# A change to a kernel

A Trainium2 kernel in raw Bass. Each change is traced through the code before it is run; then its result is given, and at the end why.

## The inputs

From the reference program:

~~~python
D_MODEL = 1024
BATCH = 1
SEQ = 512
DEPTH = 1
DEC_BATCH = 8
DEC_SEQ = 1
PAST_LEN = 4096
PAGE_SIZE = 128
D_MIX = D_MODEL
C_CONV = D_MIX // 2
C_SSM = D_MIX - C_CONV
CONV_WIDTH = 31
SSM_GROUP = 16
SSM_GROUPS = C_SSM // SSM_GROUP
SSM_STATE = 64
PEER_HEADS = 8
N_KEYS = 128
N_EXPERTS = N_KEYS * N_KEYS
PEER_TOPK = 16
D_KEY = 128
PEER_BLOCK = 128
EPS = 1e-6
DT_MIN = 1e-3
DT_MAX = 1e-1
kernel_name = "hybrid_conv_s5_peer_adaln_step"
~~~

The reference program's inputs, by name, type and shape:

~~~text
x_prompt: float32 [1, 512, 1024]
x_sample: float32 [8, 1, 1024]
state_conv: float32 [1, 8, 30, 512]
state_ssm_re: float32 [1, 8, 32, 64]
state_ssm_im: float32 [1, 8, 32, 64]
c_prompt: float32 [1, 1024]
c_sample: float32 [8, 1024]
norm1_g: float32 [1, 1024]
norm2_g: float32 [1, 1024]
w_ada: float32 [1, 1024, 6144]
b_ada: float32 [1, 6144]
w_in: float32 [1, 1024, 1536]
conv_w: float32 [1, 31, 512]
conv_b: float32 [1, 512]
conv_ln_g: float32 [1, 512]
conv_ln_b: float32 [1, 512]
ssm_lambda_re: float32 [1, 32, 64]
ssm_lambda_im: float32 [1, 32, 64]
ssm_log_dt: float32 [1, 32]
ssm_b_re: float32 [1, 32, 64, 16]
ssm_b_im: float32 [1, 32, 64, 16]
ssm_c_re: float32 [1, 32, 16, 64]
ssm_c_im: float32 [1, 32, 16, 64]
ssm_d: float32 [1, 512]
ssm_w_glu: float32 [1, 512, 512]
w_out: float32 [1, 1024, 1024]
peer_w_q: float32 [1, 1024, 1024]
peer_keys: float32 [1, 8, 2, 128, 64]
peer_u: float32 [1, 16384, 1024]
peer_v: float32 [1, 16384, 1024]
final_norm_g: float32 [1024]
w_ada_final: float32 [1024, 2048]
b_ada_final: float32 [2048]
~~~

## The kernel

This version passes the check below. Parts that the changes do not touch are left out, as marked.

~~~python
from contextlib import ExitStack
import concourse.bass as bass
from concourse import mybir
F32 = mybir.dt.float32
F32R = mybir.dt.float32r
U32 = mybir.dt.uint32
I32 = mybir.dt.int32
ALU = mybir.AluOpType
ACT = mybir.ActivationFunctionType
AX = mybir.AxisListType
P = 128
D = 1024
KD = D // P
TP, TS = 512, 8
T = TP + TS
L = 8
NC = TP // L
HALVES = ((0, TP // 2), (TP // 2, T))
CC = 512
CT = CC // P
CW = 31
SG, SQ, SN = 32, 16, 64
ST = SG * SN // P
HEADS, NK, TOPK, DK = 8, 128, 16, 64
# ... lines 25 to 27 left out
TILES = ((0, 128), (128, 256), (256, 384), (384, 452), (452, 520))
NTT = len(TILES)
EPS = 1e-6
NRAW = 4
RAW = 1024
JB = 8
NB = NK // JB
# ... lines 35 to 38 left out
NG = T - ND
NGT = 4
NGG = NG // NGT
NGA = GT // NGT
# ... lines 43 to 45 left out
GATE0 = 38
GATE1 = GATE0 + 74
GCH = 119
# ... lines 49 to 54 stand in the diff
SH1, SC1, G1, SH2, SC2, G2, SHF, SCF = (8 * i for i in range(8))
INV2PI = 0.15915494309189535
TWO_PI_HI = 6.28125
# ... lines 58 to 63 left out
NEG = -3.0e38
PAIR = 16
def ada(pair, first, last):
# ... lines 67 to 82 stand in the diff
NSP = len(SPLIT)
FSP = {_kind: [STREAM[_n][0] for _n in SPLIT].index(_kind) for _kind in ("in", "out", "q")}
assert NSP % 2 == 0
assert NPRE % NRAW == 0
FIRST = {}
for _n, (_kind, _f) in enumerate(STREAM):
    FIRST.setdefault(_kind, _n)
def after(eng, sem, value):
    if isinstance(value, int) and value <= 0:
        return
    eng.wait_ge(sem, value)
def build(nc, dr, out):
    with ExitStack() as base:
        def sb(stack, name, shape, dt=F32):
            return stack.enter_context(nc.sbuf_tensor(name, shape, dt))
        def sem(name):
            return base.enter_context(nc.semaphore(name))
        hd = nc.dram_tensor("act_spill", [NK, P, T], F32, kind="Internal").ap()
        gpd = nc.dram_tensor("gate_spill", [NB, P, NGS, JB * GBLK], F32, kind="Internal").ap()
        vrd = nc.dram_tensor("v_rows", [P * NK, D], F32, kind="Internal").ap()
        ud = nc.dram_tensor("u_shuffle", [SG, SQ, L, NC], F32, kind="Internal").ap()
# ... lines 104 to 107 left out
        bada = sb(base, "bada_sb", [P, NMOD])
        ngain = sb(base, "ngain_sb", [P, 3, KD])
# ... lines 110 to 112 left out
        rstd = sb(base, "rstd", [P, T])
# ... lines 114 to 118 left out
        ps = base.enter_context(nc.psum_tensor("ps", [P, 8, 512], F32))
        with ExitStack() as s5:
            with ExitStack() as lo_:
                h1lo = sb(lo_, "h1_lo", [P, KD, T], F32R)
                mixlo = sb(lo_, "mixin_lo", [P, KD, T], F32R)
            h1 = sb(s5, "h1", [P, KD, T])
            mixin = sb(s5, "mixin", [P, KD, T])
            uT = sb(s5, "uT", [P, CT, T])
            FO = sb(s5, "FO", [P, 2, ST, L, SQ])
            with ExitStack() as sp_:
                hlm = sb(sp_, "hlm", [P, 2, 2, RAW], F32R)
                rhi = sb(sp_, "rows_hi", [P, KD, T], F32R)
            ET = sb(s5, "ET", [P, 2, ST, P])
            Tm = sb(s5, "Tm", [P, SG, P])
            sb(s5, "rows_hi_end", [P, 64])
            cv = sb(s5, "conv_out", [P, CT, T])
            U = sb(s5, "U", [P, SG, NC + 2 * TS])
            S = sb(s5, "S", [P, 2, ST, NC + TS])
            ssp = sb(s5, "ssp", [P, 2, ST])
            hc = sb(s5, "hc", [P, CT, CW - 1 + TP])
            stc = sb(s5, "stc_sb", [P, CT, TS, CW])
            cw = sb(s5, "cw_sb", [P, CT, CW])
            cvec = sb(s5, "cvec_sb", [P, 4, CT])
            cT = sb(s5, "cT_sb", [P, KD, 1 + TS])
            par = sb(s5, "par_sb", [P, 3, ST])
            bm = sb(s5, "bm_sb", [P, 2, ST, SQ])
            cm = sb(s5, "cm_sb", [P, 2, ST, SQ])
            h0 = sb(s5, "h0_sb", [P, 2, ST, TS])
# ... lines 147 to 170 left out
        with ExitStack() as tk:
            hl = sb(tk, "hl", [P, 2, 2, RAW], F32R)
# ... lines 173 to 179 left out
            with ExitStack() as tp:
# ... lines 181 to 205 left out
                sc = sb(tp, "sc", [P, NTT, 2 * HEADS, NK])
# ... lines 207 to 219 left out
        s_small = sem("small_inputs_loaded")
# ... lines 221 to 230 left out
        s_rstd = sem("rstd_ready")
# ... lines 232 to 237 left out
        s_win = sem("input_projection_ready")
# ... lines 239 to 265 left out
        s_cn = sem("conv_normed")
        s_hcm = sem("conv_rows_ready")
        s_h1s = sem("h1_samples_split_hi")
        s_h1l = sem("h1_split_lo")
        s_rh = sem("rows_split_hi")
        s_rl = sem("rows_split_lo")
        s_mix = sem("mix_product_ready")
        s_x1 = sem("residual_updated")
        s_xs = sem("samples_gated_product")
        s_keys = sem("keys_loaded")
# ... lines 276 to 281 stand in the diff
        s_exi = sem("softmax_exponents_in")
        s_exo = sem("softmax_exponents_out")
        s_selp = sem("selection_transposed")
# ... lines 285 to 287 left out
        s_hi = sem("weight_tile_hi")
        s_lo = sem("weight_tile_lo")
# ... lines 290 to 298 left out
        s_w = sem("weighted_activation")
        s_wh = sem("weighted_activation_hi")
        s_wl = sem("weighted_activation_lo")
# ... lines 302 to 308 stand in the diff
        s_io = sem("iota_in_psum")
        s_go = sem("gathered_rows_copied")
        s_got = sem("gathered_rows_transposed")
# ... lines 312 to 316 left out
        for kind, _ in STREAM:
# ... lines 318 to 320 left out
            else:
                USED.append(({"ada": s_mod, "glu": s_glu}[kind], counted[kind]))
# ... lines 323 to 347 left out
        def size(t):
            return TILES[t][1] - TILES[t][0]
# ... lines 350 to 352 left out
        def natural(rows):
            return rows.rearrange("p (c i) -> p i c", i=L)
        SQ_BEFORE = {"rms1": 0, "conv": KD, "rms2": KD + CT, "final": 2 * KD + CT}
        SQU_BEFORE = {"rms1": 0, "conv": KD - 1, "rms2": KD + CT - 2, "final": 2 * KD + CT - 3}
        STAT = {"rms1": 1, "mean": 2, "conv": 3, "rms2": 4, "final": 5}
        RSTD = {"rms1": 1, "conv": 2, "rms2": 3, "final": 4}
        APPLY = {"rms1": 0, "rms2": 1, "final": 2}
        @block.sync
        def _(sp):
            def load(n):
                kind, f = STREAM[n]
                if n >= NRAW:
                    sp.wait_ge(*USED[n - NRAW])
                w = 512 if kind == "glu" else RAW
                sp.dma_start(raw[:, n % NRAW, 0:w], dr["w_" + kind][f]).then_inc(s_raw[n % NRAW], 16)
# ... lines 368 to 373 stand in the diff
                load(n)
                if n == FIRST["q"] + 1:
                    sp.wait_ge(s_Y, CT)
                    sp.dma_start(keys[:], dr["keys"]).then_inc(s_keys, 16)
            for m in range(NRAW):
                sp.wait_ge(*USED[NPRE - NRAW + m])
                sp.dma_start(raw[:, m, :], dr["u"][m]).then_inc(s_raw[m], 16)
            def peer_tile(n):
                sp.dma_start(raw[:, n % NRAW, :], dr["u"][n] if n < NK else dr["v"][n - NK])\
                    .then_inc(s_raw[n % NRAW], 16)
            def v_rows(n):
                b, q = divmod(n, KD)
                dst = vrd.rearrange("(i n) d -> i n d", n=NK)[:, b * JB:(b + 1) * JB, q * P:(q + 1) * P]
                sp.dma_start(dst, dr["v"][n].rearrange("p (j d) -> p j d", d=P)).then_inc(s_vrow, 16)
            def load_gates(b):
                sp.dma_start(GBP[b % 2][:, :, :, :].rearrange("p k j t -> p (k j t)"),
                             gpd[b].rearrange("p k n -> p (k n)")).then_inc(s_gl[b % 2], 16)
            def load_act(j):
                sp.dma_start(hring[:, j % 4, :], hd[j][:, 0:ND]).then_inc(s_hl[j % 4], 16)
            stored = 0
            for m in range(NK):
                sp.wait_ge(s_wlo, 2 * (m + 1))
                peer_tile(m + NRAW)
                sp.wait_ge(s_act, NTT + m + 1)
                sp.dma_start(hd[m], actr[:, m % HR, :]).then_inc(s_hst[m % HR], 16)
                for n in range(9 * m // 8, min(9 * (m + 1) // 8, NK)):
                    v_rows(n)
                while GBLK * (stored + 1) <= tokens_before(m):
                    sp.wait_ge(s_gev, SELC + GPB * (stored + 1))
# ... lines 403 to 406 left out
                if m == PRE:
                    for i in range(HR):
                        sp.wait_ge(s_hst[i], 16 * (m // HR))
                    for i in range(2):
                        sp.wait_ge(s_gst[i], 16 * ((NGS + 1 - i) // 2))
                    for j in range(4):
                        load_act(j)
                if m == PRE + 1:
                    load_gates(0)
                if m == PRE + 2:
                    load_gates(1)
                for j in H_AT.get(m - PRE, ()):
                    sp.wait_ge(s_w, j - 3)
                    load_act(j)
            for i in range(HR):
                sp.wait_ge(s_hst[i], 16 * NK // HR)
            for mm in range(NK):
                n = NK + mm
                if n + NRAW < 2 * NK:
                    lows_ready(sp, n, 2)
                    peer_tile(n + NRAW)
                if mm + 12 < NK:
# ... lines 429 to 437 stand in the diff
                sp.dma_start(out["y"][:, k], yo[:, k, :]).then_inc(s_out, 16)
            sp.wait_ge(s_out, 16 * KD)
        @block.gpsimd
        def _(pool):
# ... lines 442 to 449 left out
            pool.memset(XR[:, :, L:2 * L - 1, :], 0.0)
            pool.memset(XI[:, :, L:2 * L - 1, :], 0.0)
            pool.memset(Cbd[:], 0.0)
            pool.memset(U[:, :, NC:NC + 2 * TS], 0.0)
# ... lines 454 to 458 left out
            def split_lo(k, ring):
                pool.wait_ge(s_hi, k + 1)
                pool.tensor_tensor(ring[:, k % 2, 1, :], raw[:, SPLIT[k] % NRAW, :], ring[:, k % 2, 0, :].bitcast(F32),
                                   ALU.subtract).then_inc(s_lo, 1)
            def load_chunk_rows(i):
# ... lines 464 to 467 left out
                else:
                    dst, src = U[P - SQ:P, :, NC + TS:NC + 2 * TS], usd
                pool.dma_start(dst, src.rearrange("g q c -> q g c")).then_inc(s_ul, 16)
            for t in range(CT):
                pool.wait_ge(s_uev, t + 1)
                pool.dma_start(ud.rearrange("(t g) q i c -> t (g q) (i c)", t=CT)[t], uT[:, t, 0:TP]).then_inc(s_ush, 16)
                pool.dma_start(usd.rearrange("(t g) q s -> t (g q) s", t=CT)[t], uT[:, t, TP:T]).then_inc(s_ush, 16)
            pool.wait_ge(s_ush, 16 * 2 * CT)
            pool.wait_ge(s_const, 1)
            for i in range(L + 2):
                load_chunk_rows(i)
            pool.wait_ge(s_hc, CT)
            pool.dma_start(out["conv_p"], hc[:, :, TP:TP + CW - 1]).then_inc(s_os, 16)
            for c in range(CT):
                pool.dma_start(out["conv_s"][:, c], stc[:, c, :, 1:CW]).then_inc(s_os, 16)
# ... lines 483 to 485 left out
            for k in range(2, KD):
                split_lo(FSP["out"] + k, hlm)
            def low_half(n, half):
                c = slice(512 * half, 512 * half + 512)
                pool.wait_ge(s_whi, 2 * n + half + 1)
# ... lines 491 to 502 stand in the diff
                    after(pool, s_vd, g - VG + 1)
                pool.indirect_dma_start(vring[:, g % VG, c, :], None, vrd,
                                        bass.IndirectOffsetOnAxis(ap=idv[:, tok:tok + 1], axis=0))\
                    .then_inc(s_gv[g % VG], 16)
            for k in range(FSP["q"], NSP):
                split_lo(k, hl)
# ... lines 509 to 515 left out
            for i in range(HR):
                pool.wait_ge(s_hst[i], 16 * NK // HR)
            gather_acts(0)
# ... lines 519 to 535 stand in the diff
            act.wait_ge(s_trig_in, 1)
            act.activation(K[:, 12:14, :], K[:, 10:12, :], ACT.Sin).then_inc(s_trig, 1)
            def modulation_rows(pair):
                act.wait_ge(s_mod, PAIR * (pair + 1))
                after(act, s_adt, pair)
                act.activation(adaR[:], ps[:, 6, :], ACT.Copy).then_inc(s_ade, 1)
            def split_hi(k, ring):
                n_ = SPLIT[k] if k < NSP else NPRE + k - NSP
                act.wait_ge(s_raw[n_ % NRAW], 16 * (n_ // NRAW + 1))
                act.activation(ring[:, k % 2, 0, :], raw[:, n_ % NRAW, :], ACT.Copy).then_inc(s_hi, 1)
# ... lines 546 to 550 left out
            def root(norm):
                act.wait_ge(s_rec, RSTD[norm])
                act.activation(rstd[:], rstd[:], ACT.Sqrt).then_inc(s_rstd, 1)
            def shifts(norm, dst, first):
                for k in range(KD):
                    act.wait_ge(s_hs, APPLY[norm] * (KD + 1) + k + 2)
                    act.activation(dst[:, k, 0:TP], dst[:, k, 0:TP], ACT.Identity,
                                   bias=mods[:, first + k, 0:1]).then_inc(s_h, 1)
# ... lines 559 to 561 left out
            modulation_rows(0)
            act.wait_ge(s_hs, 1)
            act.activation(rhi[:, :, TP:T], h1[:, :, TP:T], ACT.Copy).then_inc(s_h1s, 1)
            for k in range(KD):
                act.wait_ge(s_hs, k + 2)
                act.activation(rhi[:, k, 0:TP], h1[:, k, 0:TP], ACT.Identity,
                               bias=mods[:, SH1 + k, 0:1]).then_inc(s_h, 1)
                if k in (2, 5):
                    split_hi(FSP["in"] + k // 3, hlm)
            for t in range(CT):
                act.wait_ge(s_win, t + 1)
                split_hi(FSP["in"] + t + 2, hlm)
                for h, (a, b) in enumerate(HALVES):
                    last = act.activation(uT[:, t, a:b], ps[:, in_bank(t) + h, 0:b - a], ACT.Copy)
                last.then_inc(s_uev, 1)
            for t in range(CT):
                for w in (CT + 2 * t, CT + 2 * t + 1):
                    act.wait_ge(s_win, w + 1)
                    if w + 2 < 3 * CT:
                        split_hi(FSP["in"] + w + 2, hlm)
                after(act, s_hc, t)
# ... lines 583 to 590 stand in the diff
                if e < 4:
                    dst, src = Kt[:, e, :], src[:, 0:MQ]
                elif e < 12:
                    dst = ET[:, (e - 4) // 4, 4 * (e % 4):4 * (e % 4) + 4, :].rearrange("p t n -> p (t n)")
                else:
                    n4, ih = divmod(e - 12, 2)
                    dst = Tm[:, 8 * n4:8 * n4 + 8, 64 * ih:64 * ih + 64].rearrange("p g (i q) -> p i g q", q=SQ)
                    src = src.rearrange("p (i g q) -> p i g q", i=4, g=8)
                act.activation(dst, src, ACT.Copy).then_inc(s_prepe, 1)
            act.wait_ge(s_V, 1)
            for a in range(2):
                for b in range(3):
# ... lines 603 to 608 stand in the diff
                act.activation(Ysb[:, b].rearrange("p i (g h q) -> p g h i q", h=2, q=SQ)[:, :, g2],
                               ps[0:NC + TS, 4 * g2 + b, :].rearrange("p (g i q) -> p g i q", g=4, i=L),
                               ACT.Copy).then_inc(s_Ye, 1)
            def gelu_y(t):
                act.wait_ge(s_yt, t + 1)
                for h in range(2):
                    act.activation(yT[:, t, h * 256:(h + 1) * 256].rearrange("p (i c) -> p i c", i=4),
                                   ps[:, 4 * h + t, 0:4 * (NC + TS)].rearrange("p (i c) -> p i c", i=4)[:, :, 0:NC],
                                   ACT.Gelu_apprx_tanh)
                act.activation(yT[:, t, TP:T], ps[:, t, NC:NC + TS], ACT.Gelu_apprx_tanh).then_inc(s_z, 1)
# ... lines 619 to 623 left out
            gelu_y(CT - 1)
            for t in range(CT):
                act.wait_ge(s_glu, t + 1)
# ... lines 627 to 647 stand in the diff
                    split_hi(FSP["out"] + k + 2, hlm)
                act.wait_ge(s_x1, k + 1)
# ... lines 650 to 659 stand in the diff
            for k in range(KD):
                act.wait_ge(s_hs, KD + 1 + k + 2)
                act.activation(h2[:, 0, k, 0:TP], h2f[:, k, 0:TP], ACT.Identity,
                               bias=mods[:, SH2 + k, 0:1]).then_inc(s_h, 1)
            def peer_hi(n, half):
# ... lines 665 to 669 left out
                act.activation(hl[:, n % 2, 0, c], raw[:, n % NRAW, c], ACT.Copy).then_inc(s_whi, 1)
            modulation_rows(3)
            for k in range(KD):
                act.wait_ge(s_q, k + 1)
                if k + 2 < KD:
                    split_hi(FSP["q"] + k + 2, hl)
                else:
                    peer_hi(k + 2 - KD, 0)
                    peer_hi(k + 2 - KD, 1)
                for h, (a, b) in enumerate(HALVES):
                    last = act.activation(qT[:, k, a:b], ps[:, 2 * (k % 2) + h, 0:b - a], ACT.Copy)
# ... lines 681 to 687 stand in the diff
                last.then_inc(s_act, 1)
            def final_squares(q):
                act.wait_ge(s_x1, NK + q + 1)
# ... lines 691 to 693 left out
            def activation(m):
                act.wait_ge(s_ph, 2 * (m + 1))
                after(act, s_hst[m % HR], 16 * (m // HR))
                for h, (a, b) in enumerate(HALVES):
                    last = act.activation(actr[:, m % HR, a:b], ps[:, 2 * (m % 2) + h, 0:b - a], ACT.Gelu_apprx_tanh)
                last.then_inc(s_act, 1)
            def exponents(first, last, done):
                act.wait_ge(s_exi, done)
                n = size(first)
                act.activation(selv[0:n, first:last, 2, :], expo[0:n, first:last, :], ACT.Exp).then_inc(s_exo, 1)
            def gate_copy(g):
                step, i = divmod(g, GPB)
# ... lines 706 to 708 left out
                act.activation(stage[:, step % 2, :, 4 * i:4 * i + 4].rearrange("p j t -> p t j"),
                               ps[:, 4 + g % 2, :].rearrange("p (t j) -> p t j", t=4), ACT.Copy).then_inc(s_gev, 1)
            def weighted_hi(j):
                act.wait_ge(s_w, j + 1)
                if j % JB == 0 and j >= JB:
                    act.wait_ge(s_ph, 2 * (NK + JB * (j // JB - 1)))
                act.activation(WHL[j // JB % 2][:, 0, j % JB, :], wf[:, j % 2, :], ACT.Copy).then_inc(s_wh, 1)
            copied = 0
            for m in range(NK):
# ... lines 718 to 728 left out
                if m == GATE0 - 1:
                    act.wait_ge(s_selp, 1)
                    for kind in range(3):
                        act.activation(selT[:, kind, 0:ND], ps[:, 4 + kind, 0:ND], ACT.Copy).then_inc(s_gev, 1)
                if m == GCH - 3:
                    exponents(TPD, NTT, 2)
                if m == GCH - 1:
                    act.wait_ge(s_selp, 2)
                    act.activation(selT[:, :, ND:T], ps[:, 4:7, 0:NG], ACT.Copy).then_inc(s_gev, 1)
                for j in W_AT.get(m - PRE, ()):
                    weighted_hi(j)
            for mm in range(NK):
# ... lines 741 to 745 left out
                if mm in SET_END:
# ... lines 747 to 749 left out
                    act.activation(gout[:], ps[:, b:b + 2, :].rearrange("p a n -> p (a n)"), ACT.Copy).then_inc(s_go, 1)
# ... lines 751 to 756 left out
        def _(dve):
# ... lines 758 to 786 left out
            dve.wait_ge(s_small, 16 * NSMALL)
# ... lines 788 to 842 left out
            def split_lo(k):
                dve.wait_ge(s_hi, k + 1)
                dve.tensor_tensor(hlm[:, k % 2, 1, :], raw[:, SPLIT[k] % NRAW, :], hlm[:, k % 2, 0, :].bitcast(F32),
                                  ALU.subtract).then_inc(s_lo, 1)
# ... lines 847 to 851 left out
            def modulations(pair):
                dve.wait_ge(s_adt, pair + 1)
                cols = ps[:, 7, :].rearrange("p (j g s) -> p g j s", j=4, g=4)[:, :, :, 0:1 + TS]
                f0 = PAIR * pair
                dve.tensor_tensor(mods[:, f0:f0 + PAIR, :].rearrange("p (g j) s -> p g j s", g=4), cols,
                                  bada[:, f0:f0 + PAIR].rearrange("p (g j o) -> p g j o", g=4, o=1).broadcast_to(
                                      [P, 4, 4, 1 + TS]), ALU.add).then_inc(s_mods, 1)
                dve.wait_ge(s_mods, pair + 1)
# ... lines 860 to 862 left out
            def reciprocals(norm, width):
                dve.wait_ge(s_stat, STAT[norm])
                for h, (a, b) in enumerate(HALVES):
                    last = dve.tensor_scalar(rstd[:, a:b], ps[:, 4 + h, 0:b - a], 1.0 / width, EPS, ALU.mult, ALU.add)
                link(last)
                dve.reciprocal(rstd[:], rstd[:]).then_inc(s_rec, 1)
            def variance(norm, width):
                reciprocals(norm, width)
                dve.wait_ge(s_rstd, RSTD[norm])
# ... lines 872 to 882 left out
            for g2 in range(2):
                rows = slice(64 * g2, 64 * g2 + 64)
                dve.tensor_copy(Cbd[rows, 0, :, g2, :], cm[rows, 0])
                dve.tensor_scalar(Cbd[rows, 1, :, g2, :], cm[rows, 1], -1.0, None, ALU.mult).then_inc(s_Xr, 1)
# ... lines 887 to 891 left out
            dve.wait_ge(s_rstd, RSTD["rms1"])
# ... lines 893 to 899 left out
            for q in range(KD):
                dve.wait_ge(s_h, q + 1)
                dve.scalar_tensor_tensor(h1lo[:, q, 0:TP], h1[:, q, 0:TP], mods[:, SH1 + q, 0:1],
                                         rhi[:, q, 0:TP].bitcast(F32), ALU.add, ALU.subtract).then_inc(s_h1l, 1)
# ... lines 904 to 907 left out
            dve.tensor_tensor(XI[:, :, 0:L, :], XI[:, :, 0:L, :], xt, ALU.add).then_inc(s_Xr, 1)
# ... lines 909 to 916 left out
            def conv_rows(t):
                dve.wait_ge(s_win, CT + 2 * t + 2)
# ... lines 919 to 928 left out
            def conv_taps(count, tiles):
                for _ in range(count):
                    t = min(tiles, key=lambda u: taps[u])
                    w = taps[t]
                    if w == CW:
                        return
                    if w == 0:
                        dve.wait_ge(s_hc, t + 1)
                        ins = dve.tensor_scalar(cv[:, t, 0:TP], hc[:, t, 0:TP], cw[:, t, 0:1], cvec[:, 0, t:t + 1],
                                                ALU.mult, ALU.add)
                    else:
                        dve.wait_ge(s_cv, tapped_at[t])
                        ins = dve.scalar_tensor_tensor(cv[:, t, 0:TP], hc[:, t, w:w + TP], cw[:, t, w:w + 1], cv[:, t, 0:TP],
                                                       ALU.mult, ALU.add)
                    ins.then_inc(s_cv, 1)
                    taps[t] += 1
                    tapped_at[t] = sum(taps)
            conv_rows(0)
            conv_taps(4, (0,))
            split_lo(FSP["in"] + 8)
            conv_taps(6, (0,))
            split_lo(FSP["in"] + 9)
            conv_rows(1)
            conv_taps(4, (0, 1))
            split_lo(FSP["in"] + 10)
            conv_taps(6, (0, 1))
            split_lo(FSP["in"] + 11)
# ... lines 956 to 962 stand in the diff
            dve.wait_ge(s_prepe, 4)
# ... lines 964 to 969 stand in the diff
            dve.wait_ge(s_hc, CT)
            for t in range(CT):
                last = dve.tensor_tensor(prod[:, t], stc[:, t],
                                         cw[:, t, :].rearrange("p (o w) -> p o w", o=1).broadcast_to([P, TS, CW]), ALU.mult)
            link(last)
            link(dve.tensor_reduce(cv[:, :, TP:T], prod, AX.X, ALU.add))
            link(dve.tensor_tensor(cv[:, :, TP:T], cv[:, :, TP:T],
                                   cvec[:, 0, :].rearrange("p (t o) -> p t o", o=1).broadcast_to([P, CT, TS]), ALU.add))
            dve.memset(R[:, 0, :, 0:1], 1.0)
            link(dve.memset(R[:, 1, :, 0:1], 0.0))
            for i in range(6):
# ... lines 981 to 986 stand in the diff
            tt(wt[:], vi, R[:, 1], ALU.mult)
            tt(W2[:, 0], W2[:, 0], wt[:], ALU.add)
# ... lines 989 to 991 left out
            link(dve.tensor_copy(wt[:], per_state(MAG8, NC)))
            link(dve.memset(wt[:, :, 0:1], 0.0))
# ... lines 994 to 999 stand in the diff
            tt(ssp[:, 0, :], V[:, 0, :, NC - 1], wt[:, :, NC - 1], ALU.subtract)
            dve.tensor_tensor(V[:, 1, :, 0:NC], W2[:, 0], R[:, 1], ALU.mult)
            tt(wt[:], W2[:, 1], R[:, 0], ALU.mult)
            tt(S[:, 1, :, 1:NC], V[:, 1, :, 0:NC - 1], wt[:, :, 0:NC - 1], ALU.add)
            dve.tensor_tensor(ssp[:, 1, :], V[:, 1, :, NC - 1], wt[:, :, NC - 1], ALU.add)
            dve.tensor_copy(S[:, :, :, NC:NC + TS], h0[:]).then_inc(s_S, 1)
            conv_taps(CT * CW, tuple(range(CT)))
# ... lines 1007 to 1029 stand in the diff
            dve.tensor_tensor(ssn[:], ssn[:], V[:, :, :, NC + TS:NC + 2 * TS], ALU.add).then_inc(s_S, 1)
            def residual(f, first_gate, done):
                q, gate, bank = x[:, f, :], mods[:, first_gate + f, :], 2 * (f % 2)
# ... lines 1033 to 1038 left out
                dve.tensor_tensor(q[:, TP:T], q[:, TP:T], smalls[:, f, :], ALU.add).then_inc(s_x1, 1)
# ... lines 1040 to 1042 left out
            modulations(2)
            gain(1, SC2)
            variance("rms2", D)
# ... lines 1046 to 1048 left out
            dve.tensor_tensor(h2[:, 1, :, TP:T], h2f[:, :, TP:T], h2[:, 0, :, TP:T].bitcast(F32), ALU.subtract)\
                .then_inc(s_h2l, 1)
            for q in range(KD):
                dve.wait_ge(s_h, KD + q + 1)
                dve.scalar_tensor_tensor(h2[:, 1, q, 0:TP], h2f[:, q, 0:TP], mods[:, SH2 + q, 0:1],
                                         h2[:, 0, q, 0:TP].bitcast(F32), ALU.add, ALU.subtract).then_inc(s_h2l, 1)
# ... lines 1055 to 1065 stand in the diff
                c = slice(NGT * g, NGT * (g + 1))
                dve.tensor_tensor(Wd[:, g % 2, :, g % NGA], ga[:, c], selT[:, 2, ND + NGT * g:ND + NGT * (g + 1)],
                                  ALU.mult).then_inc(s_wd, 1)
            def select(t, passed):
                nt = size(t)
# ... lines 1071 to 1077 left out
                for h in range(HEADS):
                    for s in range(2):
                        top16(v16[A, h, s, :], i16[A, h, s, :], sc[A, t, 2 * h + s, :], NK)
# ... lines 1081 to 1164 left out
            def weigh(j):
# ... lines 1166 to 1170 left out
                dve.tensor_tensor(wf[:, j % 2, :].rearrange("p (k t) -> p k t", t=GBLK),
                                  hring[:, j % 4, :].rearrange("p (k t) -> p k t", t=GBLK),
                                  GBP[b % 2][:, :, jj, :], ALU.mult).then_inc(s_w, 1)
# ... lines 1174 to 1229 left out
        def _(pe):
            def tile(n_):
                pe.wait_ge(s_raw[n_ % NRAW], 16 * (n_ // NRAW + 1))
            def modulation_rows(pair, first, last_):
                for q in range(first, last_):
                    if q == 0:
                        after(pe, s_mods, pair)
                    for c in range(2):
                        n_ = STREAM.index(("ada", PAIR * pair + KD * c + q))
                        tile(n_)
                        for h in range(2):
                            g = 32 * (2 * c + h)
                            last = pe.matmul(ps[g:g + 32, 6, :], sil[:, q, :], raw[:, n_ % NRAW, h * 512:(h + 1) * 512],
                                             start=q == 0, stop=q == KD - 1)
                        last.then_inc(s_mod, 1)
            def modulation_columns(pair):
                pe.wait_ge(s_ade, pair + 1)
                for j in range(4):
                    last = pe.transpose(ps[:, 7, j * P:(j + 1) * P], adaR[:, j * P:(j + 1) * P], ident[:])
                last.then_inc(s_adt, 1)
# ... lines 1250 to 1255 left out
            def split_dense(kind, ring, rows, taken, sem_, then=lambda t: None):
                for t in range(3 * CT if kind == "in" else KD):
                    k = FSP[kind] + t
                    pe.wait_ge(s_lo, k + 1)
                    if kind == "in":
                        if 3 <= t < 7:
                            pe.wait_ge(s_uev, t - 2)
                        elif t >= 7:
                            pe.wait_ge(s_hc, (t - 5) // 2)
                    elif t >= 2:
                        pe.wait_ge(taken, t - 1)
                    if kind == "out" and t >= 3:
                        sum_squares("rms2", t - 3)
                    bank = in_bank(t) if kind == "in" else 2 * (t % 2)
                    for i, q in enumerate(K_ORDER[kind]):
                        if kind == "out" and t == 0 and (i == 0 or i >= CT):
                            pe.wait_ge(s_rl, max(1, i - CT + 2))
                        if kind != "out" and t == 0:
                            pe.wait_ge(s_h1l if kind == "in" else s_h2l, i + 2)
                        for w, r in PASSES:
                            for h, (a, b) in enumerate(HALVES):
                                last = pe.matmul(ps[:, bank + h, 0:b - a], ring[:, k % 2, w, q * P:(q + 1) * P],
                                                 rows[r][:, q, a:b], start=i == 0 and (w, r) == (0, 0),
                                                 stop=i == KD - 1 and (w, r) == (1, 0))
                    last.then_inc(sem_, 1)
                    then(t)
# ... lines 1282 to 1294 left out
            pe.wait_ge(s_sil, 1)
            modulation_rows(0, 0, KD // 2)
            pe.wait_ge(s_const, 1)
# ... lines 1298 to 1309 stand in the diff
            for e in range(20):
                if e >= 2:
                    pe.wait_ge(s_prepe, e - 1)
# ... lines 1313 to 1319 left out
                elif e < 12:
                    for j in range(4):
                        last = pe.transpose(ps[:, bank, j * P:(j + 1) * P],
                                            X[(e - 4) // 4][:, 4 * (e % 4) + j, 0:L, :].rearrange("p m q -> p (m q)"), ident[:])
                else:
                    n4, ih = divmod(e - 12, 2)
                    pe.wait_ge(s_dg, n4 + 1)
                    for j in range(4):
# ... lines 1328 to 1333 stand in the diff
            for t in range(ST):
                for g in range(2):
                    for a in range(2):
                        c = (t % 6) * (NC + 2 * TS)
# ... lines 1338 to 1350 stand in the diff
                pe.wait_ge(s_Ye, 2 * t + 2)
                for i in range(L):
                    n = NC + TS if i == 0 else NC
                    c = (i % 4) * (NC + TS)
                    last = pe.transpose(ps[:, 4 * (i // 4) + t, c:c + n], Ysb[0:n, t, i, :], ident[0:n, 0:n])
                last.then_inc(s_yt, 1)
            for t in range(ST):
                for a in range(2):
                    for g in range(2):
                        rows = slice(64 * g, 64 * g + 64)
                        last = pe.matmul(chunk_out(t, g), S[rows, a, t], FO[rows, a, t].rearrange("p i q -> p (i q)"),
# ... lines 1362 to 1368 left out
            for w in range(CT):
# ... lines 1370 to 1373 left out
                for q in range(CT):
                    if w == 0 and q >= 2:
                        pe.wait_ge(s_z, q + 1)
                    for h, (a, b) in enumerate(HALVES):
# ... lines 1378 to 1392 stand in the diff
                sum_squares("rms2", q)
            modulation_rows(3, 0, KD)
            split_dense("q", hl, (h2[:, 0], h2[:, 1]), s_qe, s_q)
            modulation_columns(3)
            pe.wait_ge(s_keys, 16)
            pe.wait_ge(s_qe, KD)
            pe.wait_ge(s_mods, 4)
# ... lines 1400 to 1405 stand in the diff
                        rows = slice(DK * part, DK * part + DK)
                        last = pe.matmul(ps[0:b - a, 4 * (1 - t % 2) + 2 * part + h // 4, (h % 4) * NK:(h % 4 + 1) * NK],
                                         qT[rows, h, a:b], keys[rows, h, :], start=True, stop=True)
                last.then_inc(s_sc, 1)
            def chosen_d():
                pe.wait_ge(s_top, 1)
                pe.wait_ge(s_act, NTT)
# ... lines 1413 to 1417 left out
            def chosen_g():
                pe.wait_ge(s_top, 2)
                pe.wait_ge(s_gev, SELC + GPB * NGS)
                for kind in range(3):
                    for t in range(TPD, NTT):
# ... lines 1423 to 1426 left out
            def row_sums(g):
                pe.wait_ge(s_wd, g + 1)
                s, j = divmod(g, NGA)
                pe.wait_ge(s_gv[g % VG], 16 * NGT * (g // VG + 1))
                for half in range(2):
                    for c in range(NGT):
                        last = pe.matmul(ps[32 * c:32 * c + 32, acc_bank(s) + half, :], Wd[:, g % 2, c, :],
                                         vring[:, g % VG, c, 512 * half:512 * half + 512], start=j == 0, stop=j == NGA - 1)
                last.then_inc(s_vd, 1)
            def token(tok):
                g, i = divmod(tok, 4)
# ... lines 1438 to 1442 left out
            def first_product(m):
                pe.wait_ge(s_act, NTT + m - 1)
                for q in range(KD):
                    if q % 4 == 0:
                        pe.wait_ge(s_wlo, 2 * m + q // 4 + 1)
                    for w, r in PASSES:
                        for h, (a, b) in enumerate(HALVES):
                            last = pe.matmul(ps[:, 2 * (m % 2) + h, 0:b - a], hl[:, m % 2, w, q * P:(q + 1) * P],
                                             h2[:, r, q, a:b], start=q == 0 and (w, r) == (0, 0),
                                             stop=q == KD - 1 and (w, r) == (1, 0))
                    if q % 4 == 3:
# ... lines 1454 to 1459 stand in the diff
                    chosen_d()
                if m == GCH - 1:
                    chosen_g()
            pe.wait_ge(s_act, NTT + NK)
            for mm in range(NK):
                b, q = divmod(mm, KD)
                if q == 0:
                    pe.wait_ge(s_wl, JB * (b + 1))
                after(pe, s_x1, KD + mm - 1 if mm >= 2 else 0)
                if b == NB - 1 and q >= 3:
                    sum_squares("final", q - 3)
                for j in range(KD):
                    if j % 4 == 0:
                        lows_ready(pe, NK + mm, j // 4 + 1)
                    for w, r in PASSES:
                        last = pe.matmul(ps[:, mm % 2, 0:ND], hl[:, mm % 2, w, j * P:(j + 1) * P], WHL[b % 2][:, r, j, :],
# ... lines 1476 to 1527 left out
def kernel(**inputs):
# ... lines 1529 to 1534 left out
    dr = {n: nc.dram_tensor(f"in_{n}", a.shape, F32, kind="ExternalInput").ap() for n, a in arrays.items()}
# ... lines 1536 to 1546 left out
~~~

## The check

Each version is built for the chip and then run in the instruction-level simulator with its race detector on. The run must end, and the outputs must be finite and agree with the reference within bounds. A version can fail by a data race, a semaphore race, a deadlock, NaN or inf, wrong values, a read of memory that it has not written, or a refusal by the build. The simulator fills memory that was never written with NaN and refuses most reads of bytes that still belong to an earlier tile.

## Change 1, to the kernel above

~~~diff
--- before.py
+++ after.py
@@ -49,6 +49,7 @@
 PRE = 120
 VR0 = 4
 VG = 2
+GA = 4
 HR = 2
 NSMALL = 12
 NMOD = 64
@@ -67,16 +68,12 @@
     return [("ada", PAIR * pair + KD * c + q) for q in range(first, last) for c in range(2)]
 def tiles_of(kind, *indices):
     return [(kind, f) for f in indices]
-STREAM = (ada(0, 0, KD) + tiles_of("in", 8, 9)
-          + ada(1, 0, 2) + tiles_of("in", 10, 11)
-          + ada(1, 2, 4) + tiles_of("in", 0, 4)
-          + ada(1, 4, 6) + tiles_of("in", 1, 5)
-          + ada(1, 6, 8) + tiles_of("in", 2, 6, 3, 7)
+STREAM = (ada(0, 0, KD) + tiles_of("in", 8, 9, 10, 11, 0, 4, 1, 5, 2, 6, 3, 7)
+          + ada(1, 0, KD)
           + tiles_of("glu", 0, 1, 2, 3)
-          + tiles_of("out", 0, 1) + ada(2, 0, 5)
-          + tiles_of("out", 2, 3) + ada(2, 5, 8)
-          + tiles_of("out", 4, 5, 6, 7)
-          + tiles_of("q", 0, 1) + ada(3, 0, 8)
+          + ada(2, 0, 6) + tiles_of("out", 0, 1)
+          + ada(2, 6, KD) + tiles_of("out", 2, 3, 4, 5, 6, 7)
+          + tiles_of("q", 0, 1) + ada(3, 0, KD)
           + tiles_of("q", 2, 3, 4, 5, 6, 7))
 NPRE = len(STREAM)
 SPLIT = [_n for _n, (_kind, _) in enumerate(STREAM) if _kind in ("in", "out", "q")]
@@ -276,6 +273,7 @@
         s_q = sem("query_product_ready")
         s_qe = sem("queries_copied")
         s_sc = sem("scores_ready")
+        s_scd = sem("scores_half_copied")
         s_h2s = sem("h2_split_hi")
         s_h2l = sem("h2_split_lo")
         s_top = sem("selection_ready")
@@ -302,7 +300,7 @@
         s_vlo = sem("v_half_tile_lo")
         s_vrow = sem("v_rows_laid_out")
         s_idx = sem("row_indices_ready")
-        s_ga = [sem(f"activations_gathered_{i}") for i in range(VG)]
+        s_ga = [sem(f"activations_gathered_{i}") for i in range(GA)]
         s_gv = [sem(f"v_rows_gathered_{i}") for i in range(VG)]
         s_wd = sem("row_weights_ready")
         s_vd = sem("v_rows_summed")
@@ -368,6 +366,11 @@
             sp.dma_start(cT[:], dr["cT"]).then_inc(s_c, 16)
             for n in range(NRAW):
                 load(n)
+            for name, t in (("par", par[:]), ("bm", bm[:]), ("cm", cm[:]), ("h0", h0[:]),
+                            ("cw", cw[:]), ("cvec", cvec[:]), ("bada", bada[:]), ("ngain", ngain[:])):
+                sp.dma_start(t, dr[name]).then_inc(s_small, 16)
+            for c in range(CT):
+                sp.dma_start(stc[:, c, :, 0:CW - 1], dr["stc"][:, c]).then_inc(s_small, 16)
             for k in range(KD):
                 sp.dma_start(x[:, k, :], dr["x"][:, k]).then_inc(s_xl, 16)
             for n in range(NRAW, NPRE):
@@ -429,9 +432,12 @@
                     sp.wait_ge(s_w, mm + JB + 1)
                     load_act(mm + 12)
                 b = mm // JB
-                if mm % JB == JB - 1 and b + 2 < NB:
+                if mm == 0:
+                    sp.wait_ge(s_w, JB)
+                    load_gates(2)
+                if mm % JB == JB - 1 and b + 3 < NB:
                     sp.wait_ge(s_w, JB * (b + 2))
-                    load_gates(b + 2)
+                    load_gates(b + 3)
             sp.wait_ge(s_hs, 3 * (KD + 1))
             for k in range(KD):
                 sp.wait_ge(s_h, 2 * KD + k + 1)
@@ -491,12 +497,12 @@
                 pool.tensor_tensor(hl[:, n % 2, 1, c], raw[:, n % NRAW, c], hl[:, n % 2, 0, c].bitcast(F32),
                                    ALU.subtract).then_inc(s_wlo, 1)
             def gather_acts(g):
-                after(pool, s_wd, g - VG + 1)
+                after(pool, s_wd, g - GA + 1)
                 for c in range(NGT):
                     tok = g * NGT + c
                     pool.indirect_dma_start(ga[:, tok:tok + 1], None, hd.rearrange("n p (t o) -> (n p t) o", o=1),
                                             bass.IndirectOffsetOnAxis(ap=ida[:, tok:tok + 1], axis=0))\
-                        .then_inc(s_ga[g % VG], 16)
+                        .then_inc(s_ga[g % GA], 16)
             def gather_v(g, c):
                 tok = g * NGT + c
                 if c == 0:
@@ -519,17 +525,14 @@
             pool.wait_ge(s_vrow, 16 * NK)
             for c in range(NGT):
                 gather_v(0, c)
+            gather_acts(1)
             for g in range(1, NGG):
-                gather_acts(g)
+                if g + 1 < NGG:
+                    gather_acts(g + 1)
                 for c in range(NGT):
                     gather_v(g, c)
         @block.scalar
         def _(act):
-            for name, t in (("par", par[:]), ("bm", bm[:]), ("cm", cm[:]), ("h0", h0[:]),
-                            ("cw", cw[:]), ("cvec", cvec[:]), ("bada", bada[:]), ("ngain", ngain[:])):
-                act.dma_start(t, dr[name]).then_inc(s_small, 16)
-            for c in range(CT):
-                act.dma_start(stc[:, c, :, 0:CW - 1], dr["stc"][:, c]).then_inc(s_small, 16)
             act.wait_ge(s_c, 16)
             act.wait_ge(s_silz, 1)
             act.activation(sil[:, :, 0:1 + TS], cT[:], ACT.Silu).then_inc(s_sil, 1)
@@ -583,8 +586,6 @@
                 for h, (a, b) in enumerate(HALVES):
                     last = act.activation(sq[:, 0, a:b], ps[:, in_bank(CT + 2 * t + 1) + h, 0:b - a], ACT.Sigmoid)
                 last.then_inc(s_sig, 1)
-                if t == 2:
-                    modulation_rows(1)
             for e in range(20):
                 act.wait_ge(s_prep, e + 1)
                 src = ps[:, 4 + e % 2, :]
@@ -603,6 +604,7 @@
                     t0, t1 = 6 * b, min(6 * b + 6, ST)
                     act.activation(V[:, a, t0:t1, :].rearrange("p t c -> p (t c)"),
                                    ps[:, 3 * a + b, 0:(t1 - t0) * (NC + 2 * TS)], ACT.Copy).then_inc(s_Ve, 1)
+            modulation_rows(1)
             def chunk_outputs(e):
                 b, g2 = divmod(e, 2)
                 act.wait_ge(s_Y, b + 1)
@@ -627,21 +629,17 @@
                 for h, (a, b) in enumerate(HALVES):
                     last = act.activation(uT[:, t, a:b], ps[:, 2 * (t % 2) + h, 0:b - a], ACT.Sigmoid)
                 last.then_inc(s_gsig, 1)
-            split_hi(FSP["out"], hlm)
-            split_hi(FSP["out"] + 1, hlm)
             act.wait_ge(s_hsm, CT)
             act.activation(rhi[:, CT:KD, :], mixin[:, CT:KD, :], ACT.Copy).then_inc(s_rh, 1)
             act.wait_ge(s_cvd, 1)
             squares("conv", cv, CT)
+            split_hi(FSP["out"], hlm)
+            split_hi(FSP["out"] + 1, hlm)
             root("conv")
             for t in range(CT):
                 act.wait_ge(s_cn, t + 1)
-                act.activation(mixin[:, t, 0:TP].rearrange("p (i c) -> p i c", i=L), natural(cv[:, t, 0:TP]), ACT.Silu,
-                               scale=cvec[:, 1, t:t + 1], bias=cvec[:, 2, t:t + 1])
-                act.activation(mixin[:, t, TP:T], cv[:, t, TP:T], ACT.Silu,
+                act.activation(mixin[:, t, :], mixin[:, t, :], ACT.Silu,
                                scale=cvec[:, 1, t:t + 1], bias=cvec[:, 2, t:t + 1]).then_inc(s_hcm, 1)
-                act.wait_ge(s_hcm, t + 1)
-                act.activation(rhi[:, t, :], mixin[:, t, :], ACT.Copy).then_inc(s_rh, 1)
             for k in range(KD):
                 if k + 2 < KD:
                     act.wait_ge(s_mix, k + 1)
@@ -650,10 +648,10 @@
                 if k >= 2:
                     act.wait_ge(s_squ, SQU_BEFORE["rms2"] + k - 1)
                 act.activation(sq[:, k % 2, :], x[:, k, :], ACT.Square).then_inc(s_sq, 1)
-                if k == 5:
+                if k == 3:
                     modulation_rows(2)
-            split_hi(FSP["q"], hl)
-            split_hi(FSP["q"] + 1, hl)
+                if k in (4, 5):
+                    split_hi(FSP["q"] + k - 4, hl)
             root("rms2")
             act.wait_ge(s_hs, KD + 1 + 1)
             act.activation(h2[:, 0, :, TP:T], h2f[:, :, TP:T], ACT.Copy).then_inc(s_h2s, 1)
@@ -681,7 +679,7 @@
                 last.then_inc(s_qe, 1)
             for t in range(NTT):
                 act.wait_ge(s_sc, t + 1)
-                for q in range(4):
+                for q in range(2):
                     part, h4 = divmod(q, 2)
                     last = act.activation(sc[0:size(t), t, 8 * h4 + part:8 * h4 + 8:2, :],
                                           ps[0:size(t), 4 * (1 - t % 2) + q, :].rearrange("p (a n) -> p a n", n=NK), ACT.Copy)
@@ -956,7 +954,6 @@
             conv_rows(2)
             conv_taps(12, (0, 1))
             conv_rows(3)
-            modulations(1)
             for i in range(5):
                 q = (k(20 + 2 * i), k(21 + 2 * i))
                 cmul([k(22 + 2 * i), k(23 + 2 * i)], q, q, k(18))
@@ -964,6 +961,7 @@
             for n4 in range(CT):
                 lag0 = Kt[:, n4, (L - 1) * SQ:L * SQ]
                 dve.scalar_tensor_tensor(lag0, mask, cvec[:, 3, n4:n4 + 1], lag0, ALU.mult, ALU.add).then_inc(s_dg, 1)
+            conv_taps(6, tuple(range(CT)))
             prod = wt[:, :, :].rearrange("p t c -> p (t c)")[:, 0:CT * TS * CW].rearrange(
                 "p (t s w) -> p t s w", t=CT, s=TS)
             dve.wait_ge(s_prep, 12)
@@ -981,6 +979,7 @@
                 m = 1 << i
                 q = [per_state(k(20 + 2 * i + a), m) for a in (0, 1)]
                 cmul([R[:, a, :, m:2 * m] for a in (0, 1)], q, [R[:, a, :, 0:m] for a in (0, 1)], wt[:, :, 0:m])
+            conv_taps(4, tuple(range(CT)))
             dve.wait_ge(s_Ve, 6)
             vr, vi = V[:, 0, :, 0:NC], V[:, 1, :, 0:NC]
             dve.tensor_tensor(W2[:, 0], vr, R[:, 0], ALU.mult)
@@ -994,6 +993,7 @@
             wtf = wt[:, :, :].rearrange("p t c -> p (t c)")
             for a in range(2):
                 link(dve.tensor_tensor_scan(W2f[:, a, :], wtf, W2f[:, a, :], 0.0, ALU.mult, ALU.add))
+            modulations(1)
             dve.tensor_tensor(V[:, 0, :, 0:NC], W2[:, 0], R[:, 0], ALU.mult)
             tt(wt[:], W2[:, 1], R[:, 1], ALU.mult)
             dve.tensor_tensor(S[:, 0, :, 1:NC], V[:, 0, :, 0:NC - 1], wt[:, :, 0:NC - 1], ALU.subtract)
@@ -1007,23 +1007,28 @@
             for t in range(CT):
                 dve.wait_ge(s_gsig, t + 1)
                 dve.tensor_tensor(mixin[:, CT + t, :], yT[:, t, :], uT[:, t, :], ALU.mult).then_inc(s_hsm, 1)
-            split_lo(FSP["out"])
             dve.wait_ge(s_stat, STAT["mean"])
             for h, (a, b) in enumerate(HALVES):
                 mean = ps[:, 4 + h, 0:b - a].rearrange("p (o n) -> p o n", o=1).broadcast_to([P, CT, b - a])
                 last = dve.scalar_tensor_tensor(cv[:, :, a:b], mean, -1.0 / CC, cv[:, :, a:b], ALU.mult, ALU.add)
             last.then_inc(s_cvd, 1)
-            split_lo(FSP["out"] + 1)
             def rows_lo(c, done):
                 dve.wait_ge(s_rh, done)
                 dve.tensor_tensor(mixlo[:, c, :], mixin[:, c, :], rhi[:, c, :].bitcast(F32),
                                   ALU.subtract).then_inc(s_rl, 1)
             rows_lo(slice(CT, KD), 1)
             dve.wait_ge(s_cvd, 1)
-            variance("conv", CC)
+            reciprocals("conv", CC)
+            split_lo(FSP["out"])
+            dve.wait_ge(s_rstd, RSTD["conv"])
             for t in range(CT):
-                dve.tensor_tensor(cv[:, t, :], cv[:, t, :], rstd[:], ALU.mult).then_inc(s_cn, 1)
+                dve.tensor_tensor(mixin[:, t, 0:TP].rearrange("p (i c) -> p i c", i=L), natural(cv[:, t, 0:TP]),
+                                  natural(rstd[:, 0:TP]), ALU.mult)
+                dve.tensor_tensor(mixin[:, t, TP:T], cv[:, t, TP:T], rstd[:, TP:T], ALU.mult).then_inc(s_cn, 1)
+            split_lo(FSP["out"] + 1)
             for t in range(CT):
+                dve.wait_ge(s_hcm, t + 1)
+                dve.tensor_copy(rhi[:, t, :], mixin[:, t, :]).then_inc(s_rh, 1)
                 rows_lo(t, t + 2)
             a1 = [PW[:, a, :, 1:2].broadcast_to([P, ST, TS]) for a in (0, 1)]
             cmul([ssn[:, 0], ssn[:, 1]], a1, [h0[:, 0], h0[:, 1]], wt[:, :, 0:TS])
@@ -1055,11 +1060,21 @@
             modulations(3)
             gain(2, SCF)
             dve.wait_ge(s_h2l, KD + 1)
+            def scores_half(t):
+                dve.wait_ge(s_sc, t + 1)
+                for q in range(2, 4):
+                    part, h4 = divmod(q, 2)
+                    last = dve.tensor_copy(sc[0:size(t), t, 8 * h4 + part:8 * h4 + 8:2, :],
+                                           ps[0:size(t), 4 * (1 - t % 2) + q, :].rearrange("p (a n) -> p a n", n=NK))
+                last.then_inc(s_scd, 1)
+            for t in range(NTT):
+                scores_half(t)
             dve.wait_ge(s_act, NTT)
+            dve.wait_ge(s_scd, NTT)
             dve.memset(Wd[:], 0.0)
             dve.tensor_copy(ps[:, 7, 0:P], iota[:]).then_inc(s_io, 1)
             def row_weights(g):
-                dve.wait_ge(s_ga[g % VG], 16 * NGT * (g // VG + 1))
+                dve.wait_ge(s_ga[g % GA], 16 * NGT * (g // GA + 1))
                 if g >= 2:
                     dve.wait_ge(s_vd, g - 1)
                     dve.memset(Wd[:, g % 2, :, (g - 2) % NGA], 0.0)
@@ -1298,12 +1313,8 @@
             column_sums(sq_rows, KD, SQ_BEFORE["rms1"], True)
             modulation_rows(0, KD // 2, KD)
             modulation_columns(0)
-            def second_modulations(t):
-                if t % 2 and t < 8:
-                    modulation_rows(1, t - 1, t + 1)
-                if t == 9:
-                    modulation_columns(1)
-            split_dense("in", hlm, (rhi, h1lo), None, s_win, second_modulations)
+            split_dense("in", hlm, (rhi, h1lo), None, s_win)
+            modulation_rows(1, 0, 2)
             pe.wait_ge(s_Xr, 3)
             pe.wait_ge(s_hc, CT - 1)
             X = (XR, XI)
@@ -1328,6 +1339,8 @@
                         m = L - 1 - (4 * ih + j)
                         last = pe.transpose(ps[:, bank, j * P:(j + 1) * P], Kt[:, n4, m * SQ:m * SQ + P], ident[:])
                 last.then_inc(s_prep, 1)
+                if e == 15:
+                    modulation_rows(1, 2, 4)
             pe.wait_ge(s_prepe, 20)
             pe.wait_ge(s_hc, CT)
             pe.wait_ge(s_ul, 16 * (L + 2))
@@ -1338,13 +1351,19 @@
                         last = pe.matmul(ps[64 * g:64 * g + 64, 3 * a + t // 6, c:c + NC + 2 * TS],
                                          ET[:, a, t, 64 * g:64 * g + 64], U[:, 2 * t + g, :], start=True, stop=True)
             last.then_inc(s_V, 1)
+            modulation_rows(1, 4, 6)
             def chunk_out(t, g):
                 return ps[0:NC + TS, 4 * g + t // 4, (t % 4) * P:(t % 4 + 1) * P]
+            def direct_chunks(g, first, last_):
+                for t in range(first, last_):
+                    pe.matmul(chunk_out(t, g), U[:, 2 * t + g, 0:NC + TS], Tm[:, 2 * t + g, :], start=t % 4 == 0, stop=False)
             pe.wait_ge(s_Ve, 6)
+            direct_chunks(0, 0, ST)
+            modulation_rows(1, 6, KD)
+            direct_chunks(1, 0, ST // 2)
+            modulation_columns(1)
             pe.wait_ge(s_mods, 2)
-            for g in range(2):
-                for t in range(ST):
-                    pe.matmul(chunk_out(t, g), U[:, 2 * t + g, 0:NC + TS], Tm[:, 2 * t + g, :], start=t % 4 == 0, stop=False)
+            direct_chunks(1, ST // 2, ST)
             pe.wait_ge(s_S, 1)
             pe.wait_ge(s_Fr, 1)
             def y_rows(t):
@@ -1378,15 +1397,15 @@
                         last = pe.matmul(ps[:, 2 * (w % 2) + h, 0:b - a], raw[:, n_ % NRAW, q * P:(q + 1) * P], yT[:, q, a:b],
                                          start=q == 0, stop=q == CT - 1)
                 last.then_inc(s_glu, 1)
-            modulation_rows(2, 0, 1)
+            modulation_rows(2, 0, 2)
             pe.wait_ge(s_cv, CT * CW)
             column_sums(lambda q: cv[:, q, :], CT, None, False)
             column_sums(sq_rows, CT, SQ_BEFORE["conv"], True)
-            modulation_rows(2, 1, 5)
+            modulation_rows(2, 2, 6)
             def third_modulations(t):
-                if t == 3:
-                    modulation_rows(2, 5, KD)
-                if t == 6:
+                if t == 0:
+                    modulation_rows(2, 6, KD)
+                if t == 4:
                     modulation_columns(2)
             split_dense("out", hlm, (rhi, mixlo), s_x1, s_mix, third_modulations)
             for q in range(KD - 3, KD):
@@ -1400,6 +1419,7 @@
             for t in range(NTT):
                 if t >= 2:
                     pe.wait_ge(s_act, t - 1)
+                    pe.wait_ge(s_scd, t - 1)
                 a, b = TILES[t]
                 for h in range(HEADS):
                     for part in range(2):
@@ -1454,6 +1474,7 @@
                         last.then_inc(s_ph, 1)
                     if slot_token(m, q) is not None:
                         token(slot_token(m, q))
+            pe.wait_ge(s_scd, NTT)
             for m in range(NK):
                 first_product(m)
                 if m == GATE0 - 1:
~~~

### Trace

1. Hunks in order.
- `GA = 4` is new.
- STREAM is reordered: all "in" tiles, ada(1), glu, ada(2) around out 0,1, the other outs, q.
- `s_scd` is new, and `s_ga` becomes GA semaphores.
- The small loads move from the scalar queue to sync.
- `load_gates` goes three ahead (GBP, `s_gl`).
- `gather_acts` runs one group ahead.
- Scalar: `modulation_rows(1)` goes after the V copies; out+0 and out+1 hi splits follow `squares("conv")`; Silu runs in place on `mixin`; `modulation_rows(2)` is at k==3; `split_hi(FSP["q"] + k - 4, hl)` is inside the residual loop at k 4 and 5; two score banks per tile instead of four.
- Vector: extra `conv_taps`, `modulations(1)` after the scan, conv norm written to `mixin`, `rhi` copied there, `scores_half`, and GA waits.
- Tensor: ada(1) rows spread out, chunks split, ada(2) moved, `s_scd` waits.

2. Stream counts. There are 64 ada, 12 in, 4 glu, 8 out and 8 q tiles, giving 96, so `NPRE % NRAW == 0` holds. NSP is 28, and FSP is in 0, out 12, q 20. ada(1) needs 16 tiles; the tensor queue takes q 0-1, 2-3, 4-5, 6-7, all before glu. The order matches.

3. Does bank 6 collide during ada(1)? Prep uses `4 + e % 2`, banks 4 and 5. V uses `3 * a + t // 6`, banks 0 to 5. `direct_chunks(0, ...)` uses banks 0-3 and `direct_chunks(1, 0, 8)` banks 4-5, both after `pe.wait_ge(s_Ve, 6)`. Banks 6 and 7 are written by `direct_chunks(1, 8, 16)` only after `s_mods` 2, which follows the vector read of bank 7. Disjoint.

4. Can ada(1) hang? Scalar waits for `s_mod` 32 after the V copies. The tensor queue reaches 32 after `s_Ve` 6, which those copies raise. Then `s_ade` 2, `s_adt` 2 and `s_mods` 2 follow, and the vector queue needs only `s_Ve` 6 before its call. `s_S` comes later, and tensor waits for it after `s_mods`. The chain runs.

5. Out tiles 0 and 1. out 0 loads once ada(2) tile 8 is consumed, out 1 once tile 9 is. Both are consumed in `modulation_rows(2, 2, 6)`, after the conv square sums. Scalar issues those squares before `split_hi(FSP["out"])`, so there is no cycle. Vector then runs `reciprocals`, `split_lo(12)`, and the `s_rstd` wait, while scalar goes on to `root`. It closes.

6. Conv norm. Vector writes `mixin[:, t]` in two instructions, with `s_cn` on the second; the scalar in-place Silu waits for `s_cn` t+1; the vector copy to `rhi` waits for `s_hcm` t+1; `rows_lo` waits for `s_rh` t+2. The first `s_rh` is scalar's and has already been waited for by `rows_lo(slice(CT, KD), 1)`. Both multiply operands use `natural`, so shapes and order match. `s_mix` 1 needs `s_rl` 5, which vector raises after `split_lo(13)`, so pool cannot take index 14 before 13.

7. Residual loop on scalar. The printed lines are:
`for k in range(KD): if k + 2 < KD: act.wait_ge(s_mix, k + 1)` with `split_hi(FSP["out"] + k + 2, hlm)`, then the `s_x1` wait and the Square, then `if k in (4, 5): split_hi(FSP["q"] + k - 4, hl)`.
By hand:
- k=0..3: splits 14, 15, 16, 17. With 0..13 done, `s_hi` is 18 after k=3.
- k=4: split 18 (out 6), `s_hi` 19; then split 20 (q 0), `s_hi` 20.
- k=5: split 19 (out 7), `s_hi` 21; then split 21 (q 1), `s_hi` 22.
- k=6,7: no split.
The order is 18, 20, 19, 21.

8. Do the consumers go by index? Pool's `split_lo(k, ring)` does `pool.wait_ge(s_hi, k + 1)` and reads `ring[:, k % 2, 0, :]` and `raw[:, SPLIT[k] % NRAW, :]`. For out 7, `range(2, KD)` ends with k = 19, so the wait is `s_hi` ≥ 20. In step 7 the value 20 is reached by the q 0 split into `hl[:, 0, 0]`, while the out 7 split into `hlm[:, 1, 0]` is still to be issued.

9. Does another line hold pool back? Pool's previous item is index 18, which needs `s_hi` 19, already there. `split_lo` contains only the `s_hi` wait. Scalar's k=5 part waits for `s_mix` 6, then writes `hlm[:, 1, 0, :]`. Pool reads that same slot after `s_hi` 20. Nothing orders read and write. Pool also writes `hlm[:, 1, 1, :]`, which index 17's matmuls (out t=5) read until `s_mix` 6; only the skipped scalar wait covered that. The raw slot of out 7 likewise relies on scalar's split at k=5 coming first: its next load waits only for `s_lo` 20.

10. Can timing hide it? Scalar raises 20 at the end of k=4, then stands at `s_mix` 6 until tensor finishes t=5. Pool is free to start as soon as 20 arrives. Besides the missing order, its low half would be made from index 17's high half. Tensor then takes `s_lo` 20 for t=7 and would multiply bad low parts. The old code had both q splits after the loop, where the indices were consecutive.

11. Is it a semaphore race instead? All `s_hi` increments come from one scalar queue in a fixed order, so the value is deterministic; the wait merely stands for the wrong instruction. The damage is unordered access to `hlm` and `raw`.

12. `modulation_rows(2)` at k==3: scalar needs `s_squ` for square 1, raised at tensor t=4 before that tile's product; the columns come after t=4 and wait for `s_ade` 3. No deadlock.

13. Scores: scalar takes q 0,1 and vector q 2,3, different banks and columns. Tensor waits for both at t ≥ 2, and for `s_scd` NTT before the products. Covered.

14. Gates: block 2 reuses GBP[0] after `s_w` 8; block 3 reuses GBP[1] after `s_w` 16; the last is 15, from b=12. Each `ga` column belongs to one token, so running further ahead overwrites nothing, and `s_ga` counts go by g // 4 on both sides.

15. Weighing: the one fault found is the split order 18, 20, 19, 21 against waits by index. It holds on every schedule as a missing order, and it comes before the peer phase. The forecast is that the race detector reports pool's `hlm`/`raw` accesses against scalar, tensor or the load; wrong values would come later.

Verdict before the run: it fails with a data race (chance of passing: 4 in 100).

### Result

The version failed with a data race.

~~~text
RaceCondition: Single-core race (core 0)
WRITE(hlm) without proper synchronization with prior op READ(hlm) which is PE instruction #1312, but this WRITE is only synchronized with PE instructions through #1282.
Prior Instruction I-12096 :  PE Matmult out=[dt.float32@ps_set+1536:[[4096, 128], [1, 264]]] in=[dt.float32r@rows_hi_set+256:[[4160, 128], [1, 264]], dt.float32r@hlm_set+3072:[[4096, 128], [1, 128]]] start_tensor_calc=False stop_tensor_calc=False tile_size=(128, 128) tile_position=(0, 0) 
Current Instruction I-1572 :  PL TensorTensor wait:S[weight_tile_hi]>=20 out=[dt.float32r@hlm_set+3072:[[4096, 128], [1, 1024]]] in=[dt.float32@raw_set+3072:[[4096, 128], [1, 1024]], dt.float32@hlm_set+2048:[[4096, 128], [1, 1024]]] op=AluOpType.subtract  update:S[weight_tile_lo]++1
~~~

## Trying a fix

Steps 7 to 9 found this fault. `S[weight_tile_hi]>=20` is pool's wait for index 19; `hlm_set+3072` is `hlm[:, 1, 1, :]`, still read by PE #1312, while pool's write is covered only through #1282. The query splits must follow index 19.

~~~diff
--- before.py
+++ after.py
@@ -651,6 +651,6 @@
                 if k == 3:
                     modulation_rows(2)
-                if k in (4, 5):
-                    split_hi(FSP["q"] + k - 4, hl)
+                if k in (6, 7):
+                    split_hi(FSP["q"] + k - 6, hl)
             root("rms2")
             act.wait_ge(s_hs, KD + 1 + 1)
~~~

The hi splits now run 18, 19, 20, 21, so `s_hi` 20 again follows scalar's `s_mix` 6 wait and its write of `hlm`. The query splits stay in the residual loop, at k = 6 and 7, where no other split is issued. They are still earlier than in the old code, so a left-out tensor sharing bytes with `hl` might race. Later hunks, masked so far, are a further risk. Chance of passing: 80 in 100.

The patched version passed the check.

The run confirms that, with the splits issued 18, 19, 20, 21, the check passes; the patched version was not run on a chip. The patch cures the fault. It gives up most of the earlier issue of the two query splits. Query tile 0 now splits after the Square at k = 6, one residual step before the place it had in the old code. Query tile 1 splits after the Square at k = 7, the last of the loop, which is where the old code issued it. So the sentence of the try that the splits are still earlier than in the old code holds for query tile 0 only. The forecast's concern about tensors sharing bytes with `hl` rested on left-out lines. No other hunk was tested alone.

## Why change 1 failed

The rule comes from the code: a wait for a count names the n-th increment and not a tile, so one engine must issue its splits in index order when consumers wait for `k + 1`. Before the change both query splits stood after the residual loop, so each of pool's waits for out tiles 2 to 7 also carried scalar's `s_mix` and `s_raw` waits for the same index.

On a chip. By the Trainium skill's architecture overview the engines run in parallel and unsynchronised access to the same memory is a real hazard. Pool could overwrite low parts in use and subtract index 17's high half from tile 7 (not run).

The trace in hindsight. The trace's forecast was right, and steps 7 to 9 decided it. The message names the write to the low half of slot 1 against a tensor read, as step 9 said. Its `raw` offset 3072 is slot 3, which fits out tile 7 at stream position 71. The unordered accesses to `hlm[:, 1, 0, :]` in steps 9 and 10 are not named by the message. The patched version, which passed, bears out the trace on banks, `s_scd`, gates and the ada(1) chain for the simulator only.

To carry over. When a split or other producer is moved within a loop on one engine, list the indices in issue order and compare each count with the consumer's `k + 1` wait, including waits the consumer inherits only through that producer.
